# A change to a kernel

A Trainium2 kernel in raw Bass. Each change is traced through the code before it is run; then its result is given, and at the end why.

## The inputs

From the reference program:

~~~python
D_MODEL = 1024
BATCH = 1
SEQ = 512
DEPTH = 2
DEC_BATCH = 8
DEC_SEQ = 1
PAST_LEN = 4096
PAGE_SIZE = 128
N_META = 16
CHUNK = 128
RET_HEADS = 4
RET_DK = 256
RET_DV = 512
RET_QK = RET_HEADS * RET_DK
RET_V = RET_HEADS * RET_DV
ROPE_BASE = 10000.0
RW_HEADS = 16
RW_N = 64
RW_C = RW_HEADS * RW_N
LORA_W = 64
LORA_A = 64
LORA_V = 32
LORA_G = 128
RWKV_IN = 3 * RW_C + LORA_W + LORA_A + LORA_G
C_IN = 2 * RET_QK + 2 * RET_V + RWKV_IN + 2 * D_MODEL
D_FF = ((8 * D_MODEL + 3 * 256 - 1) // (3 * 256)) * 256
NORM_EPS = 1e-6
LNX_EPS = 64e-5
kernel_name = 'retnet_rwkv7_parallel_hybrid_step'
_drawn_inputs = setup_inputs
def setup_inputs(seed: int = 0) -> dict:
    key = jax.random.key(seed)
    ks = jax.random.split(key, 32)
    f32 = jnp.float32
    def nrm(k, shape, scale):
        return jax.random.normal(k, shape, f32) * scale
    return {
        'x_prompt': nrm(ks[0], (BATCH, SEQ, D_MODEL), 1.0),
        'x_sample': nrm(ks[1], (DEC_BATCH, DEC_SEQ, D_MODEL), 1.0),
        'state_ret': nrm(ks[2], (DEPTH, DEC_BATCH, RET_HEADS, RET_DK, RET_DV), 0.3),
        'state_wkv': nrm(ks[3], (DEPTH, DEC_BATCH, RW_HEADS, RW_N, RW_N), 0.5),
        'state_shift': nrm(ks[4], (DEPTH, DEC_BATCH, RWKV_IN), 1.0),
        'meta_tokens': nrm(ks[5], (N_META, D_MODEL), 1.0),
        'norm_gain': 1.0 + nrm(ks[6], (DEPTH, 4, D_MODEL), 0.05),
        'w_in': nrm(ks[7], (DEPTH, D_MODEL, C_IN), D_MODEL ** -0.5),
        'w_ret_out': nrm(ks[8], (DEPTH, RET_V, D_MODEL), RET_V ** -0.5),
        'w_rwkv_out': nrm(ks[9], (DEPTH, RW_C, D_MODEL), RW_C ** -0.5),
        'w_out': nrm(ks[10], (DEPTH, D_MODEL, D_MODEL), D_MODEL ** -0.5),
        'rwkv_mu': jax.random.uniform(ks[11], (DEPTH, RWKV_IN), f32),
        'rwkv_w0': -2.0 + nrm(ks[12], (DEPTH, RW_C), 1.0),
        'rwkv_w2': nrm(ks[13], (DEPTH, LORA_W, RW_C), 0.5 * LORA_W ** -0.5),
        'rwkv_a0': nrm(ks[14], (DEPTH, RW_C), 0.1),
        'rwkv_a2': nrm(ks[15], (DEPTH, LORA_A, RW_C), 0.5 * LORA_A ** -0.5),
        'rwkv_g2': nrm(ks[16], (DEPTH, LORA_G, RW_C), LORA_G ** -0.5),
        'rwkv_kk': 0.85 + nrm(ks[17], (DEPTH, RW_C), 0.05),
        'rwkv_ka': 1.0 + nrm(ks[18], (DEPTH, RW_C), 0.05),
        'rwkv_rk': nrm(ks[19], (DEPTH, RW_C), 0.1),
        'rwkv_lnx_w': 1.0 + nrm(ks[20], (DEPTH, RW_C), 0.05),
        'rwkv_lnx_b': nrm(ks[21], (DEPTH, RW_C), 0.02),
        'rwkv_v0': 1.0 + nrm(ks[22], (DEPTH - 1, RW_C), 0.1),
        'rwkv_v1': nrm(ks[23], (DEPTH - 1, RW_C, LORA_V), RW_C ** -0.5),
        'rwkv_v2': nrm(ks[24], (DEPTH - 1, LORA_V, RW_C), 0.5 * LORA_V ** -0.5),
        'ffn_w1': nrm(ks[25], (DEPTH, D_MODEL, D_FF), D_MODEL ** -0.5),
        'ffn_w3': nrm(ks[26], (DEPTH, D_MODEL, D_FF), D_MODEL ** -0.5),
        'ffn_w2': nrm(ks[27], (DEPTH, D_FF, D_MODEL), D_FF ** -0.5),
    }
def setup_inputs(seed=0):
    import zlib
    import numpy as np
    out = dict(_drawn_inputs(seed))
    spreads = {}
    factors = {'rwkv_lnx_b': 3.514}
    for name, (base, spread) in spreads.items():
        noise = np.random.default_rng([zlib.crc32(name.encode()), seed]).standard_normal(out[name].shape)
        drawn = base * np.exp(spread * noise) if base else spread * noise
        out[name] = jnp.asarray(drawn.astype(out[name].dtype))
    for name, factor in factors.items():
        out[name] = (out[name] * factor).astype(out[name].dtype)
    return out
~~~

## The kernel

This version passes the check below. Parts that the changes do not touch are left out, as marked.

~~~python
import math
import numpy as np
import concourse.bass as bass
from concourse import mybir
F32 = mybir.dt.float32
F32R = mybir.dt.float32r
ALU = mybir.AluOpType
ACT = mybir.ActivationFunctionType
P = 128
DEPTH, D_MODEL, SEQ, N_META, NB = 2, 1024, 512, 16, 8
KT = D_MODEL // P
TP = SEQ + N_META
T = TP + NB
HALF = T // 2
NC = 5
# ... lines 16 to 18 left out
RH, DK, DV = 4, 256, 512
WH, WN = 16, 64
# ... lines 21 to 24 left out
GROUP = 4
NORM_EPS, LNX_EPS = 1e-6, 64e-5
LEVELS = (2, 4, 8, 16, 32, 64)
TAB = {}
# ... lines 29 to 33 left out
    TAB[_n] = (_at, _w)
    _at += _w
NTAB = _at
# ... lines 37 to 44 left out
def stream_order():
    out = []
    def unit(m, kt, col):
        out.extend((m, k, col) for k in range(kt))
    for h in range(RH):
        for i in range(2):
            unit("w_in", KT, 2 * h + i)
        for i in range(2):
            unit("w_in", KT, 8 + 2 * h + i)
        for i in range(4):
            unit("w_in", KT, 16 + 4 * h + i)
        for i in range(4):
            unit("w_in", KT, 32 + 4 * h + i)
    for b in range(KT // 2):
        unit("w_in", KT, 82 + b)
    for b in range(KT):
        unit("w_in", KT, 74 + b)
        unit("w_ret_out", 16, b)
    for b in range(KT // 2, KT):
        unit("w_in", KT, 82 + b)
    for b in (72, 73):
        unit("w_in", KT, b)
    for b in range(KT):
        unit("w_in", KT, 64 + b)
    for b in range(KT):
        unit("w_in", KT, 56 + b)
        unit("w_in", KT, 48 + b)
    for b in range(KT):
        unit("w_rwkv_out", KT, b)
    for b in range(KT):
        unit("w_out", KT, b)
    for b in range(FK):
        unit("ffn_w1", KT, b)
        unit("ffn_w3", KT, b)
    for b in range(KT):
        unit("ffn_w2", FK, b)
    return out
NTILES = len(stream_order())
NLOADS = NTILES // LOAD
NGROUPS = NTILES // GROUP
assert NTILES % LOAD == 0 and NLOADS % 2 == 0
class Count:
    def __init__(self, known):
        self.known = known
        self.per = dict(known.get("per", {}))
        self.now, self.sems, self.new = {}, {}, {}
    def add(self, name, event, by=1):
        self.now[name] = self.now.get(name, 0) + by
        assert event not in self.new, event
        self.new[event] = (name, self.now[name])
        return self.sems[name], by
    def after(self, *event):
        name, value = self.known.get(event, (next(iter(self.sems)), 1))
        return self.sems[name], value
    def last(self, name):
        return self.sems[name], self.now[name]
    def result(self):
        return {**self.new, "per": dict(self.now)}
def program(nc, d, known):
    C = Count(known)
    slots = known.get("slots", {})
    new_slots = {}
    phases = ("norm", "ret", "mix", "wkv", "scan", "out", "ffn")
    for e in ("pe", "vec", "act"):
        for p in phases:
            C.sems[f"{e}_{p}"] = nc.alloc_semaphore(f"{e}_{p}")
# ... lines 111 to 117 stand in the diff
    table_in, x_in, y_out = (nc.alloc_semaphore(n) for n in ("table_in", "x_in", "y_out"))
    go = {n: nc.alloc_semaphore(f"go_{n}") for n in ("pe", "act", "vec", "sp")}
    def layer_end(eng, name):
        eng.drain().then_inc(arrived, 1)
        eng.wait_ge(go[name], 1)
        eng.sem_clear(go[name])
    place = {"next": (nc.sbuf_base + 31) // 32 * 32}
# ... lines 125 to 140 left out
    sb("w_split", 3 * 2 * GROUP * P)
    w_parts = parts("w_split", 3 * 2 * GROUP * P).rearrange("p (g a n) -> p g a n", g=3, a=2)
    tab = sb("tab", NTAB)
# ... lines 144 to 147 left out
    rows = sb("rows", 3 * KT * NC + KT * NB)
    ps = nc.alloc_psum_tensor("ps", [P, 8, 512], F32)[:]
    def tb(name, rows_=P):
        a, w = TAB[name]
        return tab[0:rows_, a:a + w]
# ... lines 153 to 164 left out
    o_all = cut(arena, at, 16, T); at += 16 * T
# ... lines 166 to 175 left out
    k_row = cut(arena_r, at, 2, DK); at += 2 * DK
# ... lines 177 to 183 left out
    ks_tok = cut(yy_r, 6 * DV, DK)
    vs_tok = cut(yy_r, 6 * DV + DK, DV)
    QR = [slice(32 * i, 32 * i + NB) for i in range(4)]
    ROWS4 = 96 + NB
    st = [st0[:, 0], st0[:, 1], st1[:, 0], st1[:, 1]]
    o_sq = v
    six = [cut(arena, i * KT * T, KT, T) for i in range(6)]
    r_, k_, v_, w_, a_, kk_ = six
# ... lines 192 to 207 left out
    ws = [cut(yy, i * W1, KT, WN) for i in range(2)]
    wt = [cut(yy, (2 + i) * W1, KT, WN) for i in range(4)]
# ... lines 210 to 227 left out
    def bank2(name, rows_=P, w=HALF):
        s = slot(name)
        return ps[0:rows_, 2 * s:2 * s + 2, 0:w]
    def wide(ap, w=HALF):
        return ap.rearrange("p (a b) -> p a b", b=w)
    def tensor_engine(pe):
        with pe.Fori(0, DEPTH) as l:
# ... lines 235 to 244 left out
            def mm(phase, ins, *event):
                ins.then_inc(*C.add(f"pe_{phase}", event))
                C.new["tiles before", event] = state["tile"]
            def dense(phase, name, rhs, kt, ready=None):
                s = take(name)
                high, low_ = rhs
                for i in range(kt):
                    if ready:
                        pe.wait_ge(*C.after(*ready(i)))
                    t = state["tile"]
                    state["tile"] += 1
                    g = t // GROUP
                    if t % GROUP == 0:
                        pe.wait_ge(*C.after("w low", g))
                    cols = slice(t % GROUP * P, (t % GROUP + 1) * P)
                    wh, wl = w_parts[:, g % 3, 0, cols], w_parts[:, g % 3, 1, cols]
                    for m, (w, a) in enumerate(((wh, high), (wh, low_), (wl, high))):
                        for h in range(2):
                            ins = pe.matmul(ps[:, 2 * s + h, 0:HALF], w, a[:, i, h * HALF:(h + 1) * HALF],
                                            start=(i == 0 and m == 0), stop=(i == kt - 1 and m == 2))
                    if t % GROUP == GROUP - 1:
                        mm(phase, ins, "w used", g)
                if t % GROUP == GROUP - 1:
                    C.new["mm", name] = C.new["w used", g]
                    C.new["tiles before", ("mm", name)] = state["tile"]
                else:
                    mm(phase, ins, "mm", name)
            def small(phase, name, lhs, rhs, rows_=P):
                s = take(name)
                for i, (a, b) in enumerate(zip(lhs, rhs)):
                    for h in range(2):
                        ins = pe.matmul(ps[0:rows_, 2 * s + h, 0:HALF], a, b[:, h * HALF:(h + 1) * HALF],
                                        start=(i == 0), stop=(i == len(lhs) - 1))
                mm(phase, ins, "mm", name)
            def mean_of_sum(n):
                pe.wait_ge(*C.after("square sum", n, KT - 1))
                small("norm", (n,), [tb("mean_d")], [sq_at[n][:, 0, :]])
            def mean_square(n):
                s = take((n,))
                for i in range(KT):
                    pe.wait_ge(*C.after("squared", n, i))
                    for h in range(2):
                        ins = pe.matmul(ps[:, 2 * s + h, 0:HALF], tb("mean_d"), sq_at[n][:, i, h * HALF:(h + 1) * HALF],
                                        start=(i == 0), stop=(i == KT - 1))
                mm("norm", ins, "mm", (n,))
            pe.wait_ge(table_in, 16)
# ... lines 291 to 297 stand in the diff
                    s = take(("vt", h, c2))
                    for c in range(min(2, NC - 2 * c2)):
                        c0, n = CH[2 * c2 + c]
                        for i in range(4):
                            ins = pe.transpose(ps[0:n, 2 * s + c, i * P:(i + 1) * P], v[:, i, c0:c0 + n], tb("id"))
                    mm("ret", ins, "mm", ("vt", h, c2))
                pe.wait_ge(*C.after("k roped", h))
                for c4 in range(2):
                    s = take(("kt", h, c4))
                    for c in range(4 * c4, min(4 * c4 + 4, NC)):
                        for i in range(2):
                            a = (c % 2) * DK + i * P
                            c0, n = CH[c]
                            ins = pe.transpose(ps[0:n, 2 * s + (c % 4) // 2, a:a + P], k[:, i, c0:c0 + n], tb("id"))
                    mm("ret", ins, "mm", ("kt", h, c4))
                s = take(("kvs", h))
                for i in range(4):
                    pe.transpose(ps[0:NB, 2 * s, i * P:(i + 1) * P], v[:, i, TP:T], tb("id"))
                for i in range(2):
                    ins = pe.transpose(ps[0:NB, 2 * s + 1, i * P:(i + 1) * P], k[:, i, TP:T], tb("id"))
                mm("ret", ins, "mm", ("kvs", h))
                for j in range(NC):
# ... lines 320 to 327 left out
                    mm("ret", ins, "mm", ("sc", h, j))
                def outer(b):
                    s = take(("so", h, b))
                    pe.wait_ge(*C.after("k masked", h, b))
                    for i in range(2):
                        ins = pe.matmul(ps[:, 2 * s + i, :], k_row[:, b % 2, i * P:(i + 1) * P], vs_tok,
                                        start=True, stop=True)
                    mm("ret", ins, "mm", ("so", h, b))
                def query(b):
                    s = new_slots["so", h, b]
                    pe.wait_ge(*C.after("state", h, b))
                    for i in range(4):
                        for j in range(2):
                            ins = pe.matmul(ps[:, 2 * s, i:i + 1], st[b % 4][:, j, i * P:(i + 1) * P],
# ... lines 342 to 349 stand in the diff
                    outer(2 * i + 1)
                for i in range(4):
                    s = take(("pv", h, i))
                    for j in range(NC):
                        if i == 0:
                            pe.wait_ge(*C.after("scores", h, j))
                        for half in range(2):
# ... lines 357 to 363 left out
                    mm("ret", ins, "mm", ("pv", h, i))
                    if i == 1:
                        query(6)
                        query(7)
                s = take(("st", h))
                pe.wait_ge(*C.after("k rows", h))
                for i in range(2):
                    for c in range(NC):
                        n = CH[c][1]
# ... lines 373 to 380 stand in the diff
                dense("mix", ("gr", b), xp, KT)
                dense("mix", ("ro", b), split_o, 16, (lambda i: ("o low", i)) if b == 0 else None)
            for b in range(KT // 2, KT):
                dense("mix", ("gw", b), xp, KT)
            for b in range(2):
                dense("wkv", ("rw", 24 + b), xp, KT)
            for b in range(KT):
                dense("wkv", ("rw", 16 + b), xp, KT)
            pe.wait_ge(*C.after("lora in"))
            dense("wkv", ("rw", 8), xp, KT)
            pe.wait_ge(*C.after("shifted", 23))
            v1 = cut(lora, 4096, KT, 32)
            small("wkv", "v1", [v1[:, i, :] for i in range(KT)], [v_[:, i, :] for i in range(KT)], 32)
            def rest(b):
                dense("wkv", ("rw", b), xp, KT)
                if b == 0:
                    pe.wait_ge(*C.after("tanh"))
                small("wkv", ("w", b), [lora[:, b * P:(b + 1) * P]], [low[:, 0:T]])
                small("wkv", ("a", b), [lora[:, 1024 + b * P:1024 + (b + 1) * P]], [low[:, 0:T]])
                if b == 0:
                    pe.wait_ge(*C.after("v low"))
                small("wkv", ("vm", b), [lora[:, 3072 + b * P:3072 + (b + 1) * P]], [low[:, T:2 * T]])
            rest(0)
            for b in range(KT):
                if b + 1 < KT:
                    dense("wkv", ("rw", 9 + b), xp, KT)
                pe.wait_ge(*C.after("kk squared", b))
                small("wkv", ("kn", b), [tb("blk")], [tmp[3][:, 0:T]])
                pe.wait_ge(*C.after("rkk", b))
                small("wkv", ("bo", b), [tb("blk")], [tmp[4][:, 0:T]])
                if b + 1 < KT:
                    rest(b + 1)
            def sample_step(x_, b):
                if x_ == 2:
                    s = take(("sk", b))
                    pe.wait_ge(*C.after("s kk", b))
                    mm("scan", pe.matmul(ps[:, 2 * s, :], tb("blk"), cut(yy, 2 * W1, W1), start=True, stop=True),
                       "mm", ("sk", b))
                if x_ == 3:
                    s = take(("sv", b))
                    pe.wait_ge(*C.after("v diag", b))
                    mm("scan", pe.matmul(ps[:, 2 * s, :], tb("blk"), cut(yy, 3 * W1, W1), start=True, stop=True),
                       "mm", ("sv", b))
                if x_ == 5:
                    s = take(("sy", b))
                    pe.wait_ge(*C.after("ws new", b))
# ... lines 427 to 432 left out
            for c, (c0, n) in enumerate(CH):
                cs = slice(c0, c0 + n)
                for o in range(2):
                    u = (c, o)
                    if u == (0, 0):
                        pe.wait_ge(*C.after("scaled", KT - 1))
# ... lines 439 to 532 left out
            for b in range(KT):
                if b + 1 < KT:
                    small("out", ("mu", b + 1), [tb("blk")], [r_[:, b + 1, :]])
                pe.wait_ge(*C.after("yc squared", b))
# ... lines 537 to 552 left out
    def scalar_engine(act):
        with act.Fori(0, DEPTH) as l:
            def do(phase, ins, *event):
                ins.then_inc(*C.add(f"act_{phase}", event))
                act.wait_ge(*C.last(f"act_{phase}"))
            groups = {"next": 0}
            def split_weights(name):
                until = min(known.get(("tiles before", ("mm", name)), 0) // GROUP + 3, NGROUPS)
                for g in range(groups["next"], until):
                    n = g * GROUP // LOAD
                    if g * GROUP % LOAD == 0:
# ... lines 564 to 566 left out
                    a = g * GROUP % LOAD * P
                    act.activation(w_parts[:, g % 3, 0, :], ring[:, n % 2, a:a + GROUP * P], ACT.Copy).then_inc(
                        *C.add("act_split", ("w high", g)))
                    groups["next"] = g + 1
            def got(name):
                split_weights(name)
                act.wait_ge(*C.after("mm", name))
            def square(n, src, i):
                do("norm", act.activation(sq_at[n][:, i, :], src[:, i, :], ACT.Square), "squared", n, i)
            def high(phase, dst, src, *event):
                do(phase, act.activation(dst, src, ACT.Copy), *event)
# ... lines 578 to 581 left out
            def rsqrt(phase, buf, name, eps, scale=1.0):
                got(name)
                e = TAB["eps"][0] + eps
                do(phase, act.activation(wide(buf), bank2(name), ACT.Ln, bias=tab[:, e:e + 1], scale=scale), "free", name)
                do(phase, act.activation(buf, buf, ACT.Exp, scale=-0.5), "rsqrt", name)
            act.wait_ge(x_in, 16)
            for i in range(KT):
                square("n0", x, i)
            rsqrt("norm", rs_at["n0"], ("n0",), 0)
            high_xn("n0")
            for h in range(RH):
                for i in range(4):
                    got((f"v{i}", h))
                    if i == 0 and h:
                        act.wait_ge(*C.after("mm", ("on", h - 1)))
# ... lines 597 to 602 stand in the diff
                    c, m = 2 * c2, min(2, NC - 2 * c2)
                    n = CH[c + m - 1][1]
                    do("ret", act.activation(v_tok[0:n, c:c + m, :], ps[0:n, 2 * s:2 * s + m, :], ACT.Copy),
                       "free", ("vt", h, c2))
                for c4 in range(2):
                    got(("kt", h, c4))
                    s = slot(("kt", h, c4))
                    cl = range(4 * c4, min(4 * c4 + 4, NC))
                    for c in cl:
                        a = (c % 2) * DK
                        kd = TAB["kdec"][0] + h * NC + c
                        n = CH[c][1]
                        do("ret", act.activation(k_tok[0:n, c, :], ps[0:n, 2 * s + (c % 4) // 2, a:a + DK], ACT.Copy,
                                                 scale=tab[0:n, kd:kd + 1]), "k row", h, c)
                    C.new["free", ("kt", h, c4)] = C.new["k row", h, cl[-1]]
                C.new["k rows", h] = C.new["k row", h, NC - 1]
# ... lines 619 to 621 left out
                    act.wait_ge(*C.after("ks zero"))
                for a in (0, 2):
                    high("ret", vs_tok[QR[a]], ps[0:NB, 2 * s, :], "v high row", h, a)
                for a in (0, 1):
                    high("ret", ks_tok[QR[a]], ps[0:NB, 2 * s + 1, 0:DK], "k high row", h, a)
                def sample_out(b):
                    act.wait_ge(*C.after("sample out", h, b))
# ... lines 629 to 642 stand in the diff
                       "free", ("pv", h, i))
# ... lines 644 to 654 stand in the diff
                got(("gw", b))
                if b >= 2:
                    act.wait_ge(*C.after("gate out", b - 2))
                do("mix", act.activation(wide(gw_t[b % 2]), bank2(("gw", b)), ACT.Sigmoid), "free", ("gw", b))
            for b in range(KT // 2):
                for i in range(4 * b, 4 * b + 4):
                    high("mix", split_o[0][:, i, :], o_all[:, i, :], "o high", i)
                rwkv_gate(b)
            for b in range(KT):
# ... lines 664 to 666 left out
                do("mix", act.activation(wide([rope_a, rope_b][b % 2]), bank2(("gr", b)), ACT.Sigmoid), "free", ("gr", b))
# ... lines 668 to 670 left out
            act.wait_ge(*C.after("gate out", KT - 2))
            act.wait_ge(*C.after("gate out", KT - 1))
            act.wait_ge(*C.after("y parked"))
            do("wkv", act.activation(tmp[0][:, 0:1], tab[:, TAB["id"][0]:TAB["id"][0] + 1], ACT.Copy, scale=0.0), "z0")
            do("wkv", act.activation(tmp[1][:, 0:1], tab[:, TAB["id"][0]:TAB["id"][0] + 1], ACT.Copy, scale=0.0), "z1")
            seen = []
            def raw(i):
# ... lines 678 to 682 left out
                do("wkv", act.activation(wide(tmp[n % 2][:, 1:T + 1]), bank2(("rw", i)), ACT.Copy), "free", ("rw", i))
                do("wkv", act.activation(sh_new[:, i, :], tmp[n % 2][:, TP:T + 1], ACT.Copy), "shift kept", i)
# ... lines 685 to 691 left out
            got("v1")
            act.wait_ge(*C.after("low zero"))
            do("wkv", act.activation(wide(low[0:32, T:2 * T]), bank2("v1", 32), ACT.Copy), "v low")
            C.new["free", "v1"] = C.new["v low",]
            for b in range(KT):
# ... lines 697 to 700 left out
                if b:
                    act.wait_ge(*C.after("scaled", b - 1))
# ... lines 703 to 712 left out
                act.wait_ge(*C.after("kk raw", b))
# ... lines 714 to 725 left out
            for c, (c0, n) in enumerate(CH):
                for o in range(2):
# ... lines 728 to 733 left out
                    if u == (0, 0):
                        act.wait_ge(*C.after("scaled", KT - 1))
# ... lines 736 to 768 left out
            def high_r(b):
                act.wait_ge(*C.after("y gated", b))
# ... lines 771 to 813 left out
    def vector_engine(vec):
        with vec.Fori(0, DEPTH) as l:
            def do(phase, ins, *event):
                ins.then_inc(*C.add(f"vec_{phase}", event))
                vec.wait_ge(*C.last(f"vec_{phase}"))
            def got(name):
                vec.wait_ge(*C.after("mm", name))
            def mul(phase, out, a, b, *event):
                do(phase, vec.tensor_tensor(out, a, b, ALU.mult), *event)
            def low_part(phase, split, i, src, *event):
                do(phase, vec.tensor_tensor(split[1][:, i, :], src, split[0][:, i, :].bitcast(F32), ALU.subtract), *event)
            def sum_squares(n):
                vec.wait_ge(*C.after("squared", n, 0))
                for i in range(1, KT):
                    vec.wait_ge(*C.after("squared", n, i))
                    do("norm", vec.tensor_tensor(sq_at[n][:, 0, :], sq_at[n][:, 0, :], sq_at[n][:, i, :], ALU.add),
                       "square sum", n, i)
            def norm_add(n, src, gain):
                vec.wait_ge(*C.after("rsqrt", (n,)))
                for i in range(KT):
                    do("norm", vec.scalar_tensor_tensor(ntmp[n][0], src[:, i, :], pr("gain", gain * KT + i), rs_at[n],
                                                        ALU.mult, ALU.mult), "scaled part", n, i)
                    do("norm", vec.tensor_tensor(x[:, i, :], x[:, i, :], ntmp[n][0], ALU.add), "added", n, i)
            def norm_split(n, gain):
# ... lines 838 to 843 left out
                for i in range(KT):
                    do("norm", vec.scalar_tensor_tensor(ntmp[n][i % 2], x[:, i, :], pr("gain", gain * KT + i), rs_at[n],
                                                        ALU.mult, ALU.mult), "raw", n, i)
# ... lines 847 to 850 left out
            zeros = tab[:, 0:2 * DK]
            do("ret", vec.tensor_scalar(k_row, zeros.rearrange("p (a b) -> p a b", a=2), 0.0, None, ALU.mult), "k row zero")
            do("ret", vec.tensor_scalar(vs_tok, zeros, 0.0, None, ALU.mult), "vs zero")
            do("ret", vec.tensor_scalar(ks_tok, tab[:, 0:DK], 0.0, None, ALU.mult), "ks zero")
            do("ret", vec.memset(low[:, T:2 * T], 0.0), "low zero")
# ... lines 856 to 858 left out
            for h in range(RH):
                for t, dst, sc in (("q", q, 1.0), ("k", k, DK ** -0.5)):
                    got((t + "0", h))
                    got((t + "1", h))
                    a, b = bank2((t + "0", h)), bank2((t + "1", h))
                    cos, sin, ra, rb = (wide(z) for z in (tb("cos"), tb("sin"), rope_a, rope_b))
                    for i, (m, n, op) in enumerate(((a, b, ALU.subtract), (b, a, ALU.add))):
                        do("ret", vec.scalar_tensor_tensor(ra, m, sc, cos, ALU.mult, ALU.mult), "ra", t, h, i)
                        do("ret", vec.scalar_tensor_tensor(rb, n, sc, sin, ALU.mult, ALU.mult), "rb", t, h, i)
                        if i == 1:
# ... lines 869 to 874 stand in the diff
                    do("ret", vec.tensor_tensor(vs_tok[QR[a]], ps[0:NB, 2 * s, :], vs_tok[QR[0]].bitcast(F32), ALU.subtract),
                       "v low row", h, a)
                for a in (2, 3):
# ... lines 878 to 883 stand in the diff
                    s = slot(("sc", h, j))
                    for half in range(2):
                        a, b = max(half * HB, j * L), (half + 1) * HB
                        if a >= b:
                            continue
                        n = CH[j][1]
                        do("ret", vec.tensor_tensor(sT[j][0:n, a - j * L:b - j * L], ps[0:n, 2 * s + half, a - half * HB:HB],
# ... lines 891 to 908 stand in the diff
                        do("ret", vec.scalar_tensor_tensor(st[b % 4], st[b % 4], GAMMA[h],
# ... lines 910 to 915 stand in the diff
                    mul("ret", o_all[:, 4 * h + i, :], o_all[:, 4 * h + i, :], g[:, i, :],
                        *(("o gated", h) if i == 3 else ("o part", h, i)))
            for i in range(16):
                vec.wait_ge(*C.after("o high", i))
                low_part("mix", split_o, i, o_all[:, i, :], "o low", i)
            vec.wait_ge(*C.after("pst out", RH - 1))
            vec.wait_ge(*C.after("rst out", RH - 1, NB - 2))
            vec.wait_ge(*C.after("rst out", RH - 1, NB - 1))
            for b in range(KT):
                vec.wait_ge(*C.after("free", ("gr", b)))
                got(("ro", b))
                mul("mix", wide(y[:, b, :]), bank2(("ro", b)), wide([rope_a, rope_b][b % 2]), "free", ("ro", b))
            seen = []
            vec.wait_ge(*C.after("shift in"))
            def shift(i, dst):
# ... lines 931 to 934 left out
                do("wkv", vec.tensor_tensor(tmp[2][:, 0:TP], rw[:, 0:TP], rw[:, 1:TP + 1], ALU.subtract), "diff", i)
                do("wkv", vec.tensor_tensor(tmp[2][:, TP:T], sh_in[:, i, :], rw[:, TP + 1:T + 1], ALU.subtract), "diff s", i)
                do("wkv", vec.scalar_tensor_tensor(dst, tmp[2][:, 0:T], pr("mu", i), rw[:, 1:T + 1], ALU.mult, ALU.add),
# ... lines 938 to 940 left out
            for b in range(KT):
                shift(16 + b, v_[:, b, :])
            EM = math.exp(-0.5)
            for b in range(KT):
# ... lines 945 to 947 left out
                do("wkv", vec.tensor_scalar(tmp[2][:, 0:T], w_[:, b, :], -EM, None, ALU.mult), "log decay", b)
                do("wkv", vec.tensor_tensor_scan(tmp[6][:, 0:NC * L], tb("keep"), tmp[2][:, 0:NC * L], 0.0, ALU.mult, ALU.add),
# ... lines 950 to 952 left out
                do("wkv", vec.tensor_copy(rows[:, r0:r0 + NC], cum[:, :, L // 2]), "mid", b)
                do("wkv", vec.tensor_copy(rows[:, 3 * KT * NC + b * NB:3 * KT * NC + (b + 1) * NB], tmp[2][:, TP:T]),
                   "sample decay", b)
                do("wkv", vec.tensor_tensor(cum, cum, bc(rows[:, r0:r0 + NC], L), ALU.subtract), "from mid", b)
                do("wkv", vec.tensor_copy(rows[:, r0 + NC:r0 + 2 * NC], cum[:, :, L - 1]), "ends", b)
                do("wkv", vec.tensor_copy(rows[:, r0 + 2 * NC - 1:r0 + 2 * NC], tmp[6][:, TP - 1:TP]), "end", b)
                do("wkv", vec.tensor_tensor(w_[:, b, 0:TP], tmp[6][:, 0:TP], tmp[2][:, 0:TP], ALU.subtract), "e", b)
# ... lines 960 to 962 left out
                do("wkv", vec.tensor_tensor(tmp[4][:, 0:T], kk_[:, b, :], v_[:, b, :], ALU.subtract), "vf - v", b)
                mul("wkv", tmp[4][:, 0:T], tmp[4][:, 0:T], tmp[3][:, 0:T], "vf part", b)
                do("wkv", vec.tensor_tensor(v_[:, b, :], v_[:, b, :], tmp[4][:, 0:T], ALU.add), "v mixed", b)
                do("wkv", vec.tensor_scalar(kk_[:, b, :], k_[:, b, :], pr("kkw", b), None, ALU.mult), "kk raw", b)
                vec.wait_ge(*C.after("free", ("a", b)))
                do("wkv", vec.tensor_scalar(tmp[2][:, 0:T], a_[:, b, :], -1.0, pr("ka", b), ALU.add, ALU.mult), "a ka", b)
                do("wkv", vec.scalar_tensor_tensor(k_[:, b, :], tmp[2][:, 0:T], 1.0, k_[:, b, :], ALU.add, ALU.mult),
                   "k'", b)
                do("wkv", vec.scalar_tensor_tensor(tmp[4][:, 0:T], r_[:, b, :], pr("rk", b), k_[:, b, :], ALU.mult,
                                                   ALU.mult), "rkk", b)
                got(("kn", b))
                do("wkv", vec.tensor_scalar(wide(tmp[3][:, 0:T]), bank2(("kn", b)), 1e-24, None, ALU.max), "floor", b)
                C.new["free", ("kn", b)] = C.new["floor", b]
                vec.wait_ge(*C.after("rsqrt", ("kn", b)))
                mul("wkv", kk_[:, b, :], kk_[:, b, :], tmp[3][:, 0:T], "kk", b)
                mul("wkv", a_[:, b, :], a_[:, b, :], kk_[:, b, :], "b", b)
                vec.wait_ge(*C.after("sample rows", b))
                do("wkv", vec.scalar_tensor_tensor(kk_[:, b, 0:TP], kk_[:, b, 0:TP], -1.0, w_[:, b, 0:TP], ALU.mult,
                                                   ALU.mult), "kn", b)
                mul("wkv", r_[:, b, 0:TP], r_[:, b, 0:TP], tmp[5][:, 0:TP], "r scaled", b)
                mul("wkv", k_[:, b, 0:TP], k_[:, b, 0:TP], tmp[6][:, 0:TP], "k scaled", b)
                mul("wkv", a_[:, b, 0:TP], a_[:, b, 0:TP], tmp[6][:, 0:TP], "b scaled", b)
                got(("bo", b))
# ... lines 986 to 1010 stand in the diff
                        lo = slice(e * WN, (e + 1) * WN)
                        do("scan", vec.tensor_copy(r_[lo, :, TP + b], ps[lo, 2 * slot(("sy", b)) + e, 0:KT]),
                           "sy done" if e else "sy half done", b)
                    C.new["free", ("sy", b)] = C.new["sy done", b]
            do("scan", vec.memset(s_wkv, 0.0), "s zero")
            do("scan", vec.memset(s_mid, 0.0), "s mid zero")
            rr = rows[:, 0:3 * KT * NC].rearrange("p (k n c) -> p k n c", n=3, c=NC)
            for c, (c0, n) in enumerate(CH):
                for o in range(2):
# ... lines 1020 to 1025 left out
                    for e in range(2):
                        hs = slice(e * WN, (e + 1) * WN)
                        mul("scan", s_mid[hs, :, e, :], s_wkv[hs, own, :], bc(rr[hs, own, 0, c], WN),
# ... lines 1029 to 1033 left out
                    def mask_(m, k=4):
                        return bcm(tb(m, n)[:, 0:n], k)
                    def gram_masks(name, half, pairs, first, second):
# ... lines 1037 to 1040 left out
                        for t, (m, w) in enumerate(((first, "incl_st"), (second, "strict_st"))):
                            for bk in range(banks):
                                src = ps[0:n, 2 * s + bk, 0:4 * n].rearrange("p (a t b) -> p a t b", a=2, t=2)[:, :, t, :]
                                j = 4 * half + pairs[0] + 2 * bk
                                do("scan", vec.tensor_tensor(mats[m][0:n, j:j + 2, 0:n], src, mask_(w, 2), ALU.mult),
                                   m, u, half, pairs[0] + 2 * bk)
                        C.new["free", key] = C.new[second, u, half, pairs[-2]]
                    idl = bcm(tab[0:n, TAB["id"][0]:TAB["id"][0] + n], 4)
                    for half in range(2):
                        gram_masks("B", half, (0, 1, 2, 3), "Grb", "AT")
                        mul("scan", m4("DT", half), m4("AT", half), mask_("one_st"), "DT1", u, half)
                        do("scan", vec.tensor_tensor(m4("DT", half), m4("DT", half), idl, ALU.add), "DT", u, half, 2)
# ... lines 1053 to 1061 left out
                            do("scan", vec.tensor_tensor(m4("DT", half), m4("DT", half), b4(f"T{lv}", half), ALU.add),
                               "DT", u, half, 2 * lv)
# ... lines 1064 to 1068 left out
                    for e in range(2):
                        hs = slice(e * WN, (e + 1) * WN)
                        add = ps[hs, 2 * s, :].rearrange("p (a e b) -> p a e b", e=2, b=WN)[:, :, e, :]
                        do("scan", vec.tensor_tensor(s_wkv[hs, own, :], s_mid[hs, :, e, :], add, ALU.add), "s sum", u, e)
# ... lines 1073 to 1099 left out
            vec.wait_ge(*C.after("gate in"))
# ... lines 1101 to 1115 left out
            for b in range(FK):
                if b:
                    low_h(b - 1)
                vec.wait_ge(*C.after("f sig", b))
# ... lines 1120 to 1127 left out
    def bc(ap, n):
        return ap.unsqueeze(len(ap.shape)).broadcast_to([*ap.shape, n])
    def bcm(ap, n):
        return ap.unsqueeze(1).broadcast_to([ap.shape[0], n, ap.shape[1]])
    def sync_engine(sp):
        sp.dma_start(xx[:, 0:KT * T], d["x"]).then_inc(x_in, 16)
        sp.dma_start(tab, d["tab"]).then_inc(table_in, 16)
        with sp.Fori(0, DEPTH) as l:
            def dma(name, out, in_, *event):
                sp.dma_start(out, in_).then_inc(*C.add(name, event, 16))
# ... lines 1138 to 1146 left out
            for h in range(RH):
# ... lines 1148 to 1151 left out
                for b in range(NB):
# ... lines 1153 to 1155 left out
                    if b >= 1:
                        hb = h * NB + b + 3
                        if hb < RH * NB:
                            sp.wait_ge(*C.after("rst out", h, b - 1))
                            sp.wait_ge(*C.after("sample out", h, b - 1))
# ... lines 1161 to 1163 left out
                if (h + 1) * NB + 3 < RH * NB:
                    sp.wait_ge(*C.after("rst out", h, NB - 1))
                    sp.wait_ge(*C.after("sample out", h, NB - 1))
# ... lines 1167 to 1179 left out
            dma("vf_out", d["vf"][bass.ds(l, 1)].rearrange("a p k t -> p (a k) t"), v_, "vf out")
            sp.wait_ge(*C.after("vf out"))
            dma("vf_in", kk_, d["vf"][0], "vf in")
            sp.wait_ge(*C.after("shift kept", KT - 1))
            dma("sh_out", d["nshift"][bass.ds(l, 1)].rearrange("a p k b -> p (a k) b"), sh_new, "sh out")
            sp.wait_ge(*C.after("scaled", KT - 1))
            def load_ws(b):
                dma(f"ws_in{b % 2}", ws[b % 2], d["swkv"][bass.ds(l, 1), b].rearrange("a p k v -> p (a k) v"), "ws in", b)
            load_ws(0)
            load_ws(1)
            for b in range(NB):
                sp.wait_ge(*C.after("ws new", b))
                dma(f"ws_out{b % 2}", d["nwkv_s"][bass.ds(l, 1), b].rearrange("a p k v -> p (a k) v"), ws[b % 2], "ws out", b)
                if b + 2 < NB:
                    sp.wait_ge(*C.after("ws out", b))
                    sp.wait_ge(*C.after("mm", ("sy", b)))
                    load_ws(b + 2)
            sp.wait_ge(*C.after("ws out", NB - 2))
            sp.wait_ge(*C.after("ws out", NB - 1))
# ... lines 1199 to 1201 left out
            sp.wait_ge(*C.after("s new", (NC - 1, 1)))
# ... lines 1203 to 1206 left out
            sp.wait_ge(*C.after("y gated", KT - 1))
            dma("gate_in", gate_b, d["gate"], "gate in")
            for n in QUEUED:
                sp.wait_ge(C.sems[n], C.per.get(n, 16))
            layer_end(sp, "sp")
        sp.dma_start(d["y"], xx[:, 0:KT * T]).then_inc(y_out, 16)
        sp.wait_ge(y_out, 16)
    def pool_engine(pool):
        with pool.Fori(0, DEPTH) as l:
            def load(n):
                if n >= 2:
# ... lines 1218 to 1228 stand in the diff
                                   ALU.subtract).then_inc(*C.add("pool_split", ("w low", g)))
            pool.wait_ge(arrived, len(go))
            nums = sorted(z.num for z in of_layer)
            assert nums == list(range(nums[0], nums[-1] + 1))
            pool.dma_reset(range(nums[0], nums[-1] + 1))
            pool.sem_clear(range(nums[0], nums[-1] + 1))
            for z in go.values():
# ... lines 1236 to 1244 left out
def tables():
    t = np.zeros((P, NTAB), np.float32)
    def put(name, a):
        o, w = TAB[name]
        t[:a.shape[0], o:o + w] = a
    i = np.arange(P)
    same = (i[:, None] // WN == i[None, :] // WN)
    put("mean_d", np.full((P, P), 1.0 / D_MODEL))
    put("mean_v", np.full((P, P), 1.0 / DV))
    put("blk", same * 1.0)
    put("id", np.eye(P))
    put("id2", np.concatenate([np.eye(WN)] * 2))
    put("row8", (i[:, None] % 32 == np.arange(NB)[None, :]) * 1.0)
# ... lines 1258 to 1267 left out
    pos = np.concatenate([np.arange(TP), np.full(NB, 4096)]).astype(np.float32)
# ... lines 1269 to 1278 left out
def kernel(**inputs):
    import concourse.bacc as bacc
    from concourse.bass_utils import run_bass_kernel_spmd
    I = {n: np.asarray(a) for n, a in inputs.items()}
# ... lines 1283 to 1297 left out
    def col(a):
        return np.swapaxes(a.reshape(DEPTH, -1, P), 1, 2)
# ... lines 1300 to 1304 left out
    v1 = twice(I["rwkv_v1"]).reshape(DEPTH, KT, P, 32).transpose(0, 2, 1, 3).reshape(DEPTH, P, KT * 32)
    v2 = np.concatenate([twice(I["rwkv_v2"]), np.zeros((DEPTH, P - 32, 1024), f)], axis=1)
# ... lines 1307 to 1312 left out
    tab, dec = tables()
# ... lines 1314 to 1329 left out
    got = {n: np.asarray(r[f"out_{n}"]) for n in outs}
# ... lines 1331 to 1339 left out
~~~

## The check

Each version is built for the chip and then run in the instruction-level simulator with its race detector on. The run must end, and the outputs must be finite and agree with the reference within bounds. A version can fail by a data race, a semaphore race, a deadlock, NaN or inf, wrong values, a read of memory that it has not written, or a refusal by the build. The simulator fills memory that was never written with NaN and refuses most reads of bytes that still belong to an earlier tile. The race detector takes semaphore waits and drains, with what follows from them, as order. Queue order serves between TensorE's matmuls and transposes, except in the row-tile case below; on another engine it does not order a compute instruction's write after an earlier compute instruction's read, whatever the distance. It also counts as data races, when nothing orders them, two engines on one PSUM bank and 32-partition quadrant, reads included; two matmuls from different row tiles of one tiling mode into one bank and quadrant; and two Pool instructions in which different Q7 cores both read or both write the same 16 partitions, the cores being counted from each operand's start partition. A wait on an engine's compute instruction covers its earlier compute instructions. Most reads of SBUF or PSUM bytes last written under another tensor's name are refused, padding included.

## Change 1, to the kernel above

~~~diff
--- before.py
+++ after.py
@@ -111,7 +111,7 @@
     QUEUED = ("par_in", "lora_in", "shift_in", "dec_in", "rst_in0", "rst_in1", "rst_in2", "rst_in3", "rst_out0",
               "rst_out1", "rst_out2", "rst_out3", "pst_out", "x_parked", "x_back", "y_parked", "y_back", "gate_out0", "gate_out1", "gate_in",
               "vf_out", "vf_in", "sh_out", "ws_in0", "ws_in1", "ws_out0", "ws_out1", "wp_out")
-    for n in ("act_split", "pool_split", "w_full0", "w_full1", *QUEUED):
+    for n in ("act_split", "pool_split", "pool_scan", "w_full0", "w_full1", *QUEUED):
         C.sems[n] = nc.alloc_semaphore(n)
     arrived = nc.alloc_semaphore("arrived")
     of_layer = [*C.sems.values(), arrived]
@@ -291,7 +291,7 @@
             mean_of_sum("n0")
             xp = split_xn["n0"]
             for h in range(RH):
-                for n in ("q0", "q1", "k0", "k1", "v0", "v1", "v2", "v3"):
+                for n in ("q0", "q1", "k0", "k1", "v0", "v1", "v2", "v3", "g0"):
                     dense("ret", (n, h), xp, KT, (lambda i: ("normed", "n0", i)) if (n, h) == ("q0", 0) else None)
                 pe.wait_ge(*C.after("v copied", h))
                 for c2 in range((NC + 1) // 2):
@@ -342,8 +342,8 @@
                                             q[:, j, TP + b:TP + b + 1], start=(j == 0), stop=(j == 1))
                     mm("ret", ins, "sample out", h, b)
                 for i in range(4):
-                    dense("ret", (f"g{i}", h), xp, KT)
                     if i:
+                        dense("ret", (f"g{i}", h), xp, KT)
                         query(2 * i - 2)
                         query(2 * i - 1)
                     outer(2 * i)
@@ -373,8 +373,8 @@
                         ins = pe.matmul(ps[:, 2 * s + i, :], k_tok[0:n, c, i * P:(i + 1) * P], v_tok[0:n, c, :],
                                         start=(c == 0), stop=(c == NC - 1))
                 mm("ret", ins, "mm", ("st", h))
-                pe.wait_ge(*C.after("o squared", h))
-                small("ret", ("on", h), [tb("mean_v")] * 4, [o_sq[:, i, :] for i in range(4)])
+                pe.wait_ge(*C.after("o square sum", h, 3))
+                small("ret", ("on", h), [tb("mean_v")], [o_sq[:, 0, :]])
             for b in range(KT // 2):
                 dense("mix", ("gw", b), xp, KT)
             for b in range(KT):
@@ -597,6 +597,12 @@
                     do("ret", act.activation(wide(v[:, i, :]), bank2((f"v{i}", h)), ACT.Copy),
                        *(("v copied", h) if i == 3 else ("v part", h, i)))
                     C.new["free", (f"v{i}", h)] = C.new["v copied", h] if i == 3 else C.new["v part", h, i]
+                def gate(i):
+                    got((f"g{i}", h))
+                    if i == 0 and h:
+                        act.wait_ge(*C.after("o gated", h - 1))
+                    do("ret", act.activation(wide(g[:, i, :]), bank2((f"g{i}", h)), ACT.Sigmoid), "g sig", h, i)
+                gate(0)
                 for c2 in range((NC + 1) // 2):
                     got(("vt", h, c2))
                     s = slot(("vt", h, c2))
@@ -629,14 +635,12 @@
                     s = slot(("so", h, b))
                     do("ret", act.activation(o_all[:, 4 * h:4 * h + 4, TP + b], ps[:, 2 * s, 0:4], ACT.Copy),
                        "free", ("so", h, b))
-                for i in range(4):
-                    got((f"g{i}", h))
-                    if i == 0 and h:
-                        act.wait_ge(*C.after("o gated", h - 1))
-                    do("ret", act.activation(wide(g[:, i, :]), bank2((f"g{i}", h)), ACT.Sigmoid), "g sig", h, i)
-                    if i:
-                        sample_out(2 * i - 2)
-                        sample_out(2 * i - 1)
+                def o_square(i):
+                    do("ret", act.activation(o_sq[:, i, :], o_all[:, 4 * h + i, :], ACT.Square), "o squared", h, i)
+                for i in range(1, 4):
+                    gate(i)
+                    sample_out(2 * i - 2)
+                    sample_out(2 * i - 1)
                 for i in range(4):
                     got(("pv", h, i))
                     do("ret", act.activation(wide(o_all[:, 4 * h + i, 0:TP], HB), bank2(("pv", h, i), P, HB), ACT.Copy),
@@ -644,11 +648,13 @@
                     if i == 1:
                         sample_out(6)
                         sample_out(7)
+                        o_square(0)
+                    if i:
+                        o_square(i)
                 got(("st", h))
                 if h:
                     act.wait_ge(*C.after("pst out", h - 1))
                 do("ret", act.activation(stage, bank2(("st", h), P, 512), ACT.Copy), "free", ("st", h))
-                do("ret", act.activation(o_sq, o_all[:, 4 * h:4 * h + 4, :], ACT.Square), "o squared", h)
                 rsqrt("ret", rs_r, ("on", h), 0)
             act.wait_ge(*C.after("o gated", RH - 1))
             def rwkv_gate(b):
@@ -869,6 +875,10 @@
                             C.new["free", (t + "0", h)] = C.new["free", (t + "1", h)] = C.new["rb", t, h, i]
                         do("ret", vec.tensor_tensor(dst[:, i, :], rope_a, rope_b, op),
                            *((t + " roped", h) if i else ("half roped", t, h)))
+                def gate(i):
+                    vec.wait_ge(*C.after("g sig", h, i))
+                    mul("ret", wide(g[:, i, :]), bank2((f"g{i}", h)), wide(g[:, i, :]), "free", (f"g{i}", h))
+                gate(0)
                 vec.wait_ge(*C.after("k high row", h, 1))
                 s = slot(("kvs", h))
                 for a in (1, 3):
@@ -878,6 +888,15 @@
                     do("ret", vec.tensor_tensor(ks_tok[QR[a]], ps[0:NB, 2 * s + 1, 0:DK], ks_tok[QR[0]].bitcast(F32),
                                                 ALU.subtract), "k low row", h, a)
                 C.new["free", ("kvs", h)] = C.new["k low row", h, 3]
+                def mask(b):
+                    if b >= 2:
+                        got(("so", h, b - 2))
+                    r8 = TAB["row8"][0] + b
+                    do("ret", vec.tensor_scalar(k_row[0:ROWS4, b % 2, :], ks_tok[0:ROWS4].bitcast(F32),
+                                                tab[0:ROWS4, r8:r8 + 1], None, ALU.mult),
+                       "k masked", h, b)
+                mask(0)
+                mask(1)
                 vec.wait_ge(*C.after("dec in", h))
                 for j in range(NC):
                     got(("sc", h, j))
@@ -891,18 +910,9 @@
                                                     dec[0:n, a - j * L:b - j * L], ALU.mult),
                            *(("scores", h, j) if half else ("first scores", h, j)))
                     C.new["free", ("sc", h, j)] = C.new["scores", h, j]
-                def mask(b):
-                    if b >= 2:
-                        got(("so", h, b - 2))
-                    r8 = TAB["row8"][0] + b
-                    do("ret", vec.tensor_scalar(k_row[0:ROWS4, b % 2, :], ks_tok[0:ROWS4].bitcast(F32),
-                                                tab[0:ROWS4, r8:r8 + 1], None, ALU.mult),
-                       "k masked", h, b)
-                mask(0)
-                mask(1)
                 for i in range(4):
-                    vec.wait_ge(*C.after("g sig", h, i))
-                    mul("ret", wide(g[:, i, :]), bank2((f"g{i}", h)), wide(g[:, i, :]), "free", (f"g{i}", h))
+                    if i:
+                        gate(i)
                     for b in (2 * i, 2 * i + 1):
                         got(("so", h, b))
                         vec.wait_ge(*C.after("rst in", h, b))
@@ -910,6 +920,10 @@
                                                            bank2(("so", h, b), P, 512), ALU.mult, ALU.add), "state", h, b)
                         if b + 2 < NB:
                             mask(b + 2)
+                vec.wait_ge(*C.after("o squared", h, 0))
+                for i in range(1, 4):
+                    vec.wait_ge(*C.after("o squared", h, i))
+                    do("ret", vec.tensor_tensor(o_sq[:, 0, :], o_sq[:, 0, :], o_sq[:, i, :], ALU.add), "o square sum", h, i)
                 vec.wait_ge(*C.after("rsqrt", ("on", h)))
                 for i in range(4):
                     mul("ret", g[:, i, :], g[:, i, :], rs_r, "g scaled", h, i)
@@ -986,25 +1000,15 @@
                 mul("wkv", wide(w_[:, b, :]), bank2(("bo", b)), wide(v_[:, b, :]), "scaled", b)
                 C.new["free", ("bo", b)] = C.new["scaled", b]
             def sample_step(x_, b):
-                s_ = ws[b % 2]
                 col = lambda src: bc(src[:, :, TP + b], WN)
-                if x_ == 1:
-                    vec.wait_ge(*C.after("ws in", b))
-                    mul("scan", wt[0], s_, col(kk_), "s kk", b)
-                    mul("scan", wt[1], bcm(tb("id2"), KT), col(v_), "v diag", b)
                 if x_ == 2:
-                    wrow = rows[:, 3 * KT * NC:].rearrange("p (k b) -> p k b", b=NB)[:, :, b]
-                    mul("scan", s_, s_, bc(wrow, WN), "s w", b)
                     got(("sk", b))
                     mul("scan", wt[2], ps[:, 2 * slot(("sk", b)), :].rearrange("p (a b) -> p a b", b=WN), col(a_),
                         "free", ("sk", b))
                 if x_ == 3:
-                    do("scan", vec.tensor_tensor(s_, s_, wt[2], ALU.subtract), "s - skk b", b)
                     got(("sv", b))
                     mul("scan", wt[3], ps[:, 2 * slot(("sv", b)), :].rearrange("p (a b) -> p a b", b=WN), col(k_),
                         "free", ("sv", b))
-                if x_ == 4:
-                    do("scan", vec.tensor_tensor(s_, s_, wt[3], ALU.add), "ws new", b)
                 if x_ == 5:
                     got(("sy", b))
                     for e in range(2):
@@ -1218,11 +1222,31 @@
                     pool.wait_ge(*C.after("w low", (n - 1) * LOAD // GROUP - 1))
                 pool.dma_start(ring[:, n % 2], d["w"][bass.ds(l * NLOADS + n, 1)].rearrange("a p n -> p (a n)")).then_inc(
                     C.sems[f"w_full{n % 2}"], 16)
+            def sample(b):
+                s_ = ws[b % 2]
+                col = lambda src: bc(src[:, :, TP + b], WN)
+                wrow = rows[:, 3 * KT * NC:].rearrange("p (k b) -> p k b", b=NB)[:, :, b]
+                def do(out, a_op, b_op, op, *event):
+                    pool.tensor_tensor(out, a_op, b_op, op).then_inc(*C.add("pool_scan", event))
+                    pool.wait_ge(*C.last("pool_scan"))
+                pool.wait_ge(*C.after("ws in", b))
+                do(wt[0], s_, col(kk_), ALU.mult, "s kk", b)
+                do(wt[1], bcm(tb("id2"), KT), col(v_), ALU.mult, "v diag", b)
+                do(s_, s_, bc(wrow, WN), ALU.mult, "s w", b)
+                pool.wait_ge(*C.after("free", ("sk", b)))
+                do(s_, s_, wt[2], ALU.subtract, "s - skk b", b)
+                pool.wait_ge(*C.after("free", ("sv", b)))
+                do(s_, s_, wt[3], ALU.add, "ws new", b)
+            after_scan = stream_order().index(("w_rwkv_out", 0, 0)) // GROUP
             load(0)
             for g in range(NGROUPS):
                 n = g * GROUP // LOAD
                 if g * GROUP % LOAD == 0 and n + 1 < NLOADS:
                     load(n + 1)
+                if g == after_scan:
+                    pool.wait_ge(*C.after("scaled", KT - 1))
+                    for b in range(NB):
+                        sample(b)
                 a = g * GROUP % LOAD * P
                 pool.wait_ge(*C.after("w high", g))
                 pool.tensor_tensor(w_parts[:, g % 3, 1, :], ring[:, n % 2, a:a + GROUP * P], w_parts[:, g % 3, 0, :].bitcast(F32),
~~~

### Trace

1. The diff in order.
- Semaphores: adds `pool_scan` to `C.sems`, hence to `of_layer`.
- PE, head start: `g0` becomes the ninth dense unit, before `vt`. In the `outer` loop `g{i}` is built only for `i` of 1 to 3.
- PE, head end: `on` becomes one `mean_v` product over `o_sq[:, 0, :]`, after `("o square sum", h, 3)`.
- ACT: `gate(0)` stands after the v copies, `gate(1..3)` before the samples; `o_square(i)` sits in the `pv` loop.
- Vector: `gate(0)` after rope, `mask(0)` and `mask(1)` before the scores, three adds into `o_sq[:, 0, :]`.
- Vector scan: sample steps 1 and 4 and the `s_` updates are removed.
- Pool: `sample(b)` on `ws`, `wt`, `rows`, `kk_`, `v_`, run at group `after_scan`.

2. Does the weight stream still match PE? `stream_order` emits q, k, v and then the four g units per head. PE now runs q0, q1, k0, k1, v0 to v3, g0, then g1 to g3, the same dense order. Only small products and transposes lie between, and they take no tiles. In head 0, `g0` ends at tile 72, so ACT's `got(("g0", 0))` splits up to group 72/4+3 = 21, exclusive. Group 20 reuses the place of group 17 (tiles 68 to 71), the last one g0 uses, so no later PE unit is needed. The stream matches.

3. Can the new slot order deadlock? `take` is left out; the printed banks `2s`, `2s+1` give four slots, and a rotation is assumed for this count. Head 0, with slots counted from its first unit: q0..k1 on 0..3, v0..v3 on 0..3, g0 on 0, vt on 1, 2, 3, kt0 on 0. kt0 needs g0 free, and the vector frees it in `gate(0)`, directly after rope. That waits for `g sig 0`, which ACT issues before its first `vt` copy. kt1 is on 1, kvs on 2, sc0..sc4 on 3, 0, 1, 2, 3.
Then so0 on 0, so1 on 1, g1 on 2, so2 on 3, so3 on 0. so3 needs `sample_out(0)`, which follows `gate(1)` on ACT; PE has issued g1 and `query(0)` by then. g2 on 1, so4 on 2, so5 on 3 (needs so2, after gate 2), g3 on 0, so6 on 1, so7 on 2 (needs so4, after gate 3). pv0 is on 3, pv1 on 0, then queries 6 and 7, and pv2 on 1 needs `sample_out(6)`, which ACT runs after its pv1 copy. st and on follow on 3 and 0. No cycle appears, and the count per head is unchanged at 37.

4. `mask` moved ahead of the scores: are its inputs ready? It reads `ks_tok[0:ROWS4]`. The high rows are covered by `vec.wait_ge(*C.after("k high row", h, 1))`, the low rows by the vector's own `do` with a wait. Rows between the quadrants were zeroed at layer start. For head 1 `k_row` places 0 and 1 were last read by so6 and so7 of head 0, and `got(("so", h, b))` before each state covered those. PE starts `outer(0)` on `k masked`; `vs_tok` low rows precede it on the vector and the high rows precede `k high row` on ACT. A wait on an engine's compute instruction covers its earlier compute instructions, so this closes.

5. Is `g[:, 0]` overwritten too early? ACT `gate(0)` in head 1 comes before the transposes, but `act.wait_ge(*C.after("o gated", h - 1))` still precedes the write. "o gated" of head 0 needs `rsqrt` on ACT, already issued in head 0, so the wait ends. The PSUM slot is read by ACT, then by the vector after `g sig`: no overlap on a bank.

6. `o_sq = v`. `o_square(0)` overwrites `v[:, 0, :]`. PE's transposes of v end with `kvs`, and ACT passed `got(("kvs", h))`. Are the sample columns complete? `sample_out(6)` and `(7)` precede `o_square(0)` and `(1)` in the `i == 1` trip, and squares 2 and 3 follow their own pv copies. Each ACT `do` waits on its own count, so no stale read arises. The vector waits for squares 0 and 1, adds, then 2, then 3. The sum of four squares times 1/512 over the partitions equals the earlier four products. The next head writes v after `mm ("on", h-1)`, which follows sum 3, so the vector's reads of `o_sq[:, i]` are over. Dtypes stay those of `v`.
Event names are distinct: `("o squared", h, i)` replaces `("o squared", h)`. Its two printed users are both edited.

7. Pool placement. Tiles before `w_rwkv_out`: 384 + 32 + 192 + 32 + 16 + 64 + 128 = 848, so `after_scan` = 212. Can ACT or PE need something that Pool withholds while it samples? PE needs `w low` up to 211 before the scan; Pool has issued those. During the scan ACT's `until` is 212+3 = 215, groups 212 to 214. `LOAD` is in a left-out line; the code `g * GROUP % LOAD` and the total of 1504 tiles with an even number of loads allow 8 or 16. With 16 the three groups are in load 53, issued at group 208. With 8 they lie in loads 106 and 107, and `load(n + 1)` stands before the `if g == after_scan` block. ACT is not starved. `load(n + 1)` itself waits for `w low` 211, already issued by Pool.

8. Handshake, b = 0. Pool waits `scaled, 7`, then `ws in 0`, which SP issues after the same event. It writes `wt[0]` and `wt[1]`; PE reads `cut(yy, 2 * W1, W1)` after `s kk` and `3 * W1` after `v diag`. The vector forms `wt[2]` and signals `free sk`; Pool subtracts; `wt[3]` and `free sv` likewise; `ws new` releases PE `sy` and SP.
For b = 1, may Pool overwrite `wt[0]` while PE reads it? `free sk 0` required `mm sk 0`; `free sv 0` required `mm sv 0`. Both are behind Pool. May the vector overwrite `wt[2]` for b = 1 before Pool read it for b = 0? `mm sk 1` requires `s kk 1`, which follows `ws new 0`. `ws[0]` is reloaded for b = 2 only after `ws out 0` and `mm sy 0`, so the `ws_in0` wait sees one possible count. The last trip, b = 7, has `ws new 7` before `ws out 7` and before `sy done 7`.

9. Could the calls of `sample_step` interleave b+1's step 2 before b's step 3, which would now deadlock? The calling lines are left out. The single set of `wt` buffers fits samples run one after another; no printed line shows an overlap.

10. Are other Pool reads written? `rows` sample decays come from the vector, and ACT's `sample rows` is waited for by the vector before `scaled`; its exact operation is left out. `kk_`, `v_` sample columns are final by `scaled` (the scaling of `kk_` covers 0:TP only). `sy done` writes `r_` alone. Nothing printed overwrites those columns during the scan.

11. Legality: Pool operands are all SBUF, 128 partitions from 0, at most three dims. The PSUM products remain on the vector, as the Trainium skill's PSUM page requires, since GpSimd cannot touch PSUM. Every Pool op in `sample` is followed by a wait on its completion, stronger than the Q7 warning on its GPSIMD page asks, and each core stays on its own 16 partitions. Broadcast reads have step 0 on inputs only. `bc` and `bcm` are in `program`'s scope.

12. Clearing `pool_scan`: it is in `of_layer`, so the contiguous range covers it. Foreign waits precede their `arrived`, and Pool's own wait follows each increment, before the clear. Nothing races.

13. Weighing: no fault is established. The riskiest new access is Pool's rewrite of `wt[0]` against PE's `sk` read, closed by `pool.wait_ge(*C.after("free", ("sk", b)))`. Residual doubt lies in the left-out step schedule and left-out aliases. The forecast is a pass.

Verdict before the run: it passes the check (chance of passing: 83 in 100).

### Result

The version passed the check.

## Why change 1 passed

A near version deadlocked:

~~~text
DeadlockException: Deadlock detected!
simulate(): machine quiescent with 8 timeline(s) still parked — deadlock:
  Core 0: ACT waits for PL, PL waits for DVE, DVE waits for ACT.
  The program has branches, so an instruction said to be still to come may never run.
  Core 0: ACT is stuck at I-15644 (EventSemaphore, just before kernel.py:568): w_full1 (Sem125) is 848 and must be >= 864. PL I-20376 (DMACopy, kernel.py:1223) adds 16 on each pass of its loop, and PL is stuck in that loop at I-21642; 93 more instructions would add to it.
[cut]
~~~

From that version to this one:

~~~diff
--- before.py
+++ after.py
@@ -1238,13 +1238,14 @@
                 pool.wait_ge(*C.after("free", ("sv", b)))
                 do(s_, s_, wt[3], ALU.add, "ws new", b)
+            after_scan = stream_order().index(("w_rwkv_out", 0, 0)) // GROUP
             load(0)
             for g in range(NGROUPS):
-                if g == stream_order().index(("w_rwkv_out", 0, 0)) // GROUP:
+                n = g * GROUP // LOAD
+                if g * GROUP % LOAD == 0 and n + 1 < NLOADS:
+                    load(n + 1)
+                if g == after_scan:
                     pool.wait_ge(*C.after("scaled", KT - 1))
                     for b in range(NB):
                         sample(b)
-                n = g * GROUP // LOAD
-                if g * GROUP % LOAD == 0 and n + 1 < NLOADS:
-                    load(n + 1)
                 a = g * GROUP % LOAD * P
                 pool.wait_ge(*C.after("w high", g))
~~~

Pool now does the sample updates inside its weight loop, and while it waits there it issues no loads. The risk is that ACT needs one of them to let the scan begin.

The order is kept by `load(n + 1)` standing before `if g == after_scan:`. The tiles before `w_rwkv_out` are 384 + 32 + 192 + 32 + 16 + 64 + 128 = 848, so `after_scan` is 212. From the dense unit `("rw", 7)` on, ACT's `until` is 212 + 3 = 215, so before the scan it must also split groups 212 to 214.

The near version's message asks `w_full1` for 864 = 54 · 16. The 54th odd load is load 107. With `LOAD` 8 it holds tiles 856 to 863, so group 214 needs it, and it is issued at group 212. `LOAD` is not printed, but one instruction plus "93 more" gives 94 loads per parity, 188 in all, and 1504 / 188 = 8.

There `sample` stood first: 53 · 16 = 848 had arrived, Pool waited for DVE, likely at `scaled`, DVE for ACT, ACT for load 107. Here load 107 needs only `w low` 211, issued earlier.

The deciding rule is from the code: Pool issues a load in its program order, behind its blocking waits. The message shows the cycle.

The trace in hindsight. The forecast was right. Step 7 decided it: it tested whether ACT or PE could need what Pool withholds and found the line order that the near version lacks. One detail there is false: "allow 8 or 16". 4 also satisfies the printed asserts (1504 / 4 = 376, even), and with 4 group 214 would need load 214, issued only at group 213, so the line order would not have sufficed. The message's 94 loads per parity settle 8. Step 3 assumed a four-slot rotation, step 9 left the call schedule open and step 10 rested on unseen operations. The pass settles that this version neither deadlocks nor races in the simulator; a chip run is not run.

To carry over. When blocking work moves onto the engine that also issues the weight loads, find the furthest load its partners need before that work can end, with the split look-ahead and load size in numbers, and check that it is issued before the first blocking wait.
